# Router tail reworked: negated logits, predicated list merge, split slot transposes and extra PE matmuls

A Trainium2 kernel in raw Bass, reviewed for correctness before it was run.

## The reference

~~~python
import jax, jax.numpy as jnp
from jax import lax
import numpy as np
D_MODEL = 1024
BATCH = 1
SEQ = 512
DEPTH = 2
GRID_W = 64
CTX_LEN = 256
N_MIXERS = 2
N_MLA_LAYERS = (DEPTH + 1) // 2
N_CONV_LAYERS = DEPTH // 2
MLA_HEADS = 8
QK_NOPE = 128
QK_ROPE = 64
QK_DIM = QK_NOPE + QK_ROPE
V_DIM = 128
Q_LORA = 384
KV_LORA = 256
ROPE_FREQS = QK_ROPE // 4
ROPE_THETA = 10000.0
ATTN_SCALE = QK_DIM ** -0.5
Q_BLOCK = 128
CONV_WIDTH = 3
N_EXPERTS = 16
EC_CAPACITY = 2
D_EXPERT = 1024
EPS = 1e-6
ADA_INIT = 0.5
kernel_name = "hybrid_mla_shortconv_ecmoe_dit"
def rmsnorm(x, g):
    xf = x.astype(jnp.float32)
    y = xf * lax.rsqrt(jnp.mean(xf * xf, axis=-1, keepdims=True) + EPS)
    return (y * g.astype(jnp.float32)).astype(x.dtype)
def modulate(x, g, shift, scale):
    return rmsnorm(x, g) * (1 + scale) + shift
def adaln(cond, w, b):
    m = jax.nn.silu(cond) @ w + b
    return jnp.split(m, 6, axis=-1)
def axial_rope_angles(n):
    rows = n // GRID_W
    row = jnp.broadcast_to(jnp.arange(rows, dtype=jnp.float32)[:, None], (rows, GRID_W)).reshape(-1)
    col = jnp.broadcast_to(jnp.arange(GRID_W, dtype=jnp.float32)[None, :], (rows, GRID_W)).reshape(-1)
    inv = ROPE_THETA ** (-jnp.arange(ROPE_FREQS, dtype=jnp.float32) / ROPE_FREQS)
    return jnp.stack([row, col], axis=-1)[:, :, None] * inv
def apply_axial_rope(x, ang):
    cos = jnp.cos(ang)[None, :, None].astype(x.dtype)
    sin = jnp.sin(ang)[None, :, None].astype(x.dtype)
    xr = x.reshape(x.shape[:-1] + (2, 2, ROPE_FREQS))
    x1, x2 = xr[..., 0, :], xr[..., 1, :]
    out = jnp.stack([x1 * cos - x2 * sin, x2 * cos + x1 * sin], axis=-2)
    return out.reshape(x.shape)
def mla_queries(q_lat, q_norm, w_qb, q_gain, ang):
    b, n, _ = q_lat.shape
    q = (rmsnorm(q_lat, q_norm) @ w_qb).reshape(b, n, MLA_HEADS, QK_DIM)
    q = rmsnorm(q, q_gain)
    if ang is not None:
        q = jnp.concatenate([q[..., :QK_NOPE], apply_axial_rope(q[..., QK_NOPE:], ang)], axis=-1)
    return q
def mla_keys_values(kv_lat, k_rope, kv_norm, w_kvb, k_gain, ang):
    b, n, _ = kv_lat.shape
    kv = (rmsnorm(kv_lat, kv_norm) @ w_kvb).reshape(b, n, MLA_HEADS, QK_NOPE + V_DIM)
    k_nope, v = kv[..., :QK_NOPE], kv[..., QK_NOPE:]
    k_pe = jnp.broadcast_to(k_rope[:, :, None, :], (b, n, MLA_HEADS, QK_ROPE))
    k = rmsnorm(jnp.concatenate([k_nope, k_pe], axis=-1), k_gain)
    if ang is not None:
        k = jnp.concatenate([k[..., :QK_NOPE], apply_axial_rope(k[..., QK_NOPE:], ang)], axis=-1)
    return k, v
def attend(q, k, v):
    s = jnp.einsum('bqhd,bkhd->bhqk', q, k, preferred_element_type=jnp.float32) * ATTN_SCALE
    p = jax.nn.softmax(s, axis=-1).astype(v.dtype)
    return jnp.einsum('bhqk,bkhv->bqhv', p, v)
def latent_attention(q, k, v):
    b, n, h, d = q.shape
    nb = n // Q_BLOCK
    qb = jnp.moveaxis(q.reshape(b, nb, Q_BLOCK, h, d), 1, 0)
    o = lax.map(lambda qi: attend(qi, k, v), qb)
    return jnp.moveaxis(o, 0, 1).reshape(b, n, h * V_DIM)
def short_conv_mixer(h, w_in, conv_w, w_out):
    b_gate, c_gate, val = jnp.split(h @ w_in, 3, axis=-1)
    u = c_gate * val
    y = lax.conv_general_dilated(
        u, conv_w[:, None, :].astype(u.dtype), window_strides=(1,),
        padding=((CONV_WIDTH // 2, CONV_WIDTH // 2),),
        dimension_numbers=('NWC', 'WIO', 'NWC'), feature_group_count=D_MODEL)
    return (b_gate * y) @ w_out
def ec_moe(h, w_router, w_gate, w_up, w_down):
    b, n, d = h.shape
    cap = EC_CAPACITY * n // N_EXPERTS
    logits = jnp.einsum('bnd,de->ben', h, w_router, preferred_element_type=jnp.float32)
    aff = jax.nn.softmax(logits, axis=1)
    g, idx = lax.top_k(aff, cap)
    xs = jax.vmap(lambda hb, ib: hb[ib])(h, idx)
    a = jnp.einsum('becd,edf->becf', xs, w_gate)
    u = jnp.einsum('becd,edf->becf', xs, w_up)
    y = jnp.einsum('becf,efd->becd', jax.nn.silu(a) * u, w_down) * g[..., None].astype(h.dtype)
    return jax.vmap(lambda yb, ib: jnp.zeros((n, d), yb.dtype).at[ib.reshape(-1)].add(yb.reshape(-1, d)))(y, idx)
def setup_inputs(seed: int = 0) -> dict:
    key = jax.random.key(seed)
    ks = jax.random.split(key, 24)
    def nrm(k, shape, scale):
        return jax.random.normal(k, shape, jnp.float32) * scale
    return {
        "x": nrm(ks[0], (BATCH, SEQ, D_MODEL), 1.0),
        "c": nrm(ks[1], (BATCH, D_MODEL), 1.0),
        "ctx": nrm(ks[2], (BATCH, CTX_LEN, D_MODEL), 1.0),
        "c_ctx": nrm(ks[3], (D_MODEL,), 1.0),
        "norm_mix": 1.0 + nrm(ks[4], (DEPTH, D_MODEL), 0.1),
        "norm_ffn": 1.0 + nrm(ks[5], (DEPTH, D_MODEL), 0.1),
        "ada_w": nrm(ks[6], (DEPTH, D_MODEL, 6 * D_MODEL), ADA_INIT * D_MODEL ** -0.5),
        "ada_b": nrm(ks[7], (DEPTH, 6 * D_MODEL), 0.01),
        "mla_w_in": nrm(ks[8], (N_MLA_LAYERS, D_MODEL, Q_LORA + KV_LORA + QK_ROPE), D_MODEL ** -0.5),
        "mla_q_norm": 1.0 + nrm(ks[9], (N_MLA_LAYERS, Q_LORA), 0.1),
        "mla_w_qb": nrm(ks[10], (N_MLA_LAYERS, Q_LORA, MLA_HEADS * QK_DIM), Q_LORA ** -0.5),
        "mla_kv_norm": 1.0 + nrm(ks[11], (N_MLA_LAYERS, KV_LORA), 0.1),
        "mla_w_kvb": nrm(ks[12], (N_MLA_LAYERS, KV_LORA, MLA_HEADS * (QK_NOPE + V_DIM)), KV_LORA ** -0.5),
        "mla_q_gain": 1.0 + nrm(ks[13], (N_MLA_LAYERS, QK_DIM), 0.1),
        "mla_k_gain": 1.0 + nrm(ks[14], (N_MLA_LAYERS, QK_DIM), 0.1),
        "mla_w_out": nrm(ks[15], (N_MLA_LAYERS, MLA_HEADS * V_DIM, D_MODEL), (MLA_HEADS * V_DIM) ** -0.5),
        "conv_w_in": nrm(ks[16], (N_CONV_LAYERS, D_MODEL, 3 * D_MODEL), D_MODEL ** -0.5),
        "conv_w": nrm(ks[17], (N_CONV_LAYERS, CONV_WIDTH, D_MODEL), CONV_WIDTH ** -0.5),
        "conv_w_out": nrm(ks[18], (N_CONV_LAYERS, D_MODEL, D_MODEL), D_MODEL ** -0.5),
        "router_w": nrm(ks[19], (DEPTH, D_MODEL, N_EXPERTS), D_MODEL ** -0.5),
        "exp_w_gate": nrm(ks[20], (DEPTH, N_EXPERTS, D_MODEL, D_EXPERT), D_MODEL ** -0.5),
        "exp_w_up": nrm(ks[21], (DEPTH, N_EXPERTS, D_MODEL, D_EXPERT), D_MODEL ** -0.5),
        "exp_w_down": nrm(ks[22], (DEPTH, N_EXPERTS, D_EXPERT, D_MODEL), D_EXPERT ** -0.5),
    }
def reference(x, c, ctx, c_ctx, norm_mix, norm_ffn, ada_w, ada_b,
              mla_w_in, mla_q_norm, mla_w_qb, mla_kv_norm, mla_w_kvb, mla_q_gain, mla_k_gain, mla_w_out,
              conv_w_in, conv_w, conv_w_out, router_w, exp_w_gate, exp_w_up, exp_w_down):
    b, n, _ = x.shape
    ang = axial_rope_angles(n)
    for i in range(DEPTH):
        m = i // N_MIXERS
        sh_m, sc_m, g_m, sh_f, sc_f, g_f = adaln(c[:, None, :], ada_w[i], ada_b[i])
        ctx_live = any(j % N_MIXERS == 0 for j in range(i + 1, DEPTH))
        ctx_read_here = (i % N_MIXERS == 0)
        if ctx_live or ctx_read_here:
            csh_m, csc_m, cg_m, csh_f, csc_f, cg_f = adaln(c_ctx[None, None, :], ada_w[i], ada_b[i])
            hc = modulate(ctx, norm_mix[i], csh_m, csc_m)
        hx = modulate(x, norm_mix[i], sh_m, sc_m)
        if i % N_MIXERS == 0:
            q_lat, kv_lat, k_rope = jnp.split(hx @ mla_w_in[m], [Q_LORA, Q_LORA + KV_LORA], axis=-1)
            qx = mla_queries(q_lat, mla_q_norm[m], mla_w_qb[m], mla_q_gain[m], ang)
            kx, vx = mla_keys_values(kv_lat, k_rope, mla_kv_norm[m], mla_w_kvb[m], mla_k_gain[m], ang)
            kv_lat_c, k_rope_c = jnp.split(hc @ mla_w_in[m][:, Q_LORA:], [KV_LORA], axis=-1)
            kc, vc = mla_keys_values(kv_lat_c, k_rope_c, mla_kv_norm[m], mla_w_kvb[m], mla_k_gain[m], None)
            ox = latent_attention(qx, jnp.concatenate([kc, kx], axis=1), jnp.concatenate([vc, vx], axis=1))
            x = x + g_m * (ox @ mla_w_out[m])
            if ctx_live:
                qc = mla_queries(hc @ mla_w_in[m][:, :Q_LORA], mla_q_norm[m], mla_w_qb[m], mla_q_gain[m], None)
                oc = attend(qc, kc, vc).reshape(b, ctx.shape[1], MLA_HEADS * V_DIM)
                ctx = ctx + cg_m * (oc @ mla_w_out[m])
        else:
            x = x + g_m * short_conv_mixer(hx, conv_w_in[m], conv_w[m], conv_w_out[m])
            if ctx_live:
                ctx = ctx + cg_m * short_conv_mixer(hc, conv_w_in[m], conv_w[m], conv_w_out[m])
        x = x + g_f * ec_moe(modulate(x, norm_ffn[i], sh_f, sc_f), router_w[i], exp_w_gate[i], exp_w_up[i], exp_w_down[i])
        if ctx_live:
            ctx = ctx + cg_f * ec_moe(modulate(ctx, norm_ffn[i], csh_f, csc_f), router_w[i], exp_w_gate[i], exp_w_up[i], exp_w_down[i])
    return x
_drawn_inputs = setup_inputs
def setup_inputs(seed=0):
    import zlib
    import numpy as np
    out = dict(_drawn_inputs(seed))
    spreads = {}
    factors = {'ctx': 4.267,
     'ada_b': 3.113,
     'mla_q_norm': 8.0,
     'mla_kv_norm': 5.673,
     'mla_q_gain': 8.0,
     'mla_k_gain': 8.0,
     'norm_ffn': 4.217}
    for name, (base, spread) in spreads.items():
        noise = np.random.default_rng([zlib.crc32(name.encode()), seed]).standard_normal(out[name].shape)
        drawn = base * np.exp(spread * noise) if base else spread * noise
        out[name] = __import__('jax').numpy.asarray(drawn.astype(out[name].dtype))
    for name, factor in factors.items():
        out[name] = (out[name] * factor).astype(out[name].dtype)
    return out
~~~

## The kernel before

This version passed the check below.

Parts that the change does not touch are left out, as marked.

~~~python
from contextlib import ExitStack
import numpy as np
import concourse.bass as bass
from concourse import mybir
F32 = mybir.dt.float32
U32 = mybir.dt.uint32
ALU = mybir.AluOpType
ACT = mybir.ActivationFunctionType
AX = mybir.AxisListType
P = 128
BANK = 512
GRID_W = 64
ROPE_THETA = 10000.0
EPS = 1e-6
EC_CAPACITY = 2
class Chain:
    def __init__(self, eng, sem):
        self.eng, self.sem, self.n = eng, sem, 0
    def link(self, ins):
        self.n = self.n + 1
        ins.then_inc(self.sem, 1)
        self.eng.wait_ge(self.sem, self.n)
# ... lines 23 to 25 left out
def build(nc, x, c, ctx, c_ctx, norm_mix, norm_ffn, ada_w, ada_b, mla_w_in, mla_q_norm, mla_w_qb,
          mla_kv_norm, mla_w_kvb, mla_q_gain, mla_k_gain, mla_w_out, conv_w_in, conv_w, conv_w_out,
          router_w, exp_w_gate, exp_w_up, exp_w_down, ident_in, rope_in, tok_in, out):
    _, T, D = x.shape
    CX = ctx.shape[1]
    KEYS = CX + T
    KC = D // P
    XT, CT = T // P, CX // P
    NT = XT + CT
    QL, KVL = mla_q_norm.shape[1], mla_kv_norm.shape[1]
    QC, KVC = QL // P, KVL // P
    QK = mla_q_gain.shape[1]
    NOPE = P
    ROPE = QK - NOPE
    RF = ROPE // 4
    HEADS = mla_w_qb.shape[2] // QK
    PAIRS = HEADS // 2
    LAT = mla_w_in.shape[2]
    VD = mla_w_kvb.shape[2] // HEADS - NOPE
    E, FF = exp_w_gate.shape[1], exp_w_gate.shape[3]
    CAP = EC_CAPACITY * T // E
    SCALE = float(QK) ** -0.5
    HALF = D // 2
    SCR = KEYS // 2
    GROUP = 4 * BANK
    FIRST_TILES = [(0, 1), (1, 1), (2, 2), (4, 2), (6, 2)]
    FIRST_LOADS = len(FIRST_TILES)
    GROUPS = [((0, 0), (0, 1)), ((0, 2), (0, 3)), ((0, 4), (1, 4)), ((1, 0), (1, 1)), ((1, 2), (1, 3))]
    UNITS = (len(GROUPS) - 3) * KC // 2
    assert VD == P and D == FF == 2 * BANK and T == BANK and CAP * 2 == P and D == KC * P and LAT == QL + KVL + ROPE
    es = ExitStack()
    with es:
        def sb(name, cols, dt=F32, rows=P):
            return es.enter_context(nc.sbuf_tensor(name, [rows, cols], dt))[:, :]
        def sem(name):
            return es.enter_context(nc.semaphore(name))
        R = [sb(f"ring{n}", KC * FF) for n in range(3)]
        W = sb("work", 24576)
        PS = es.enter_context(nc.psum_tensor("ps", [P, 8, BANK], F32))
        def view(t, lo, *dims):
            n = int(np.prod(dims))
            v = t[:, lo:lo + n]
            if len(dims) == 2:
                v = v.rearrange("p (a b) -> p a b", b=dims[1])
            if len(dims) == 3:
                v = v.rearrange("p (a b c) -> p a b c", b=dims[1], c=dims[2])
            return v
        ident = sb("ident", P)
        cond_rows, vec_rows, ffn_rows = W[:, 20736:20736 + P], W[:, 20864:20864 + P], W[:, 20992:20992 + HALF]
        vec = sb("vec", P)
        ffn_vec = sb("ffn_vec", 48)
        NR, NFR = 79, 12
        V_NM, V_ADA, V_QN, V_KVN, V_GQ, V_GK, V_CONV = 0, 16, 48, 51, 53, 54, 55
        cond_T = view(sb("cond_T", KC * 32), 0, KC, 32)
        eps = sb("eps", 1)
        ones = sb("ones", 1)
        ada_part = [sb(f"ada_part{n}", BANK) for n in range(2)]
        junk = W[:, 20480:20480 + D]
        modv = [[view(sb(f"mod{L}{n}", 2 * KC * 2), 0, 2, KC, 2) for n in "mf"] for L in range(2)]
        scl = [[view(sb(f"scl{L}{n}", KC * 2), 0, KC, 2) for n in "mf"] for L in range(2)]
        gate_mix, gate_ffn = sb("gate_mix", D), sb("gate_ffn", HALF)
        router_w2 = [sb(f"router{L}", (KC + 1) * E) for L in range(2)]
        router = [view(r, 0, KC, E) for r in router_w2]
        fold = sb("fold", E)
        cst = sb("cst", 1)
        rope_cs = view(W, 23552, 2, XT * 2, 2 * RF)
        rope_gain = view(W, 22272, 2, ROPE)
        gqk = sb("gqk", 1)
        stat = sb("stat", 96)
        smal = sb("smal", 64)
        probs = sb("probs", E)
        aff = view(sb("aff", XT * E), 0, XT, E)
        affTs = [W[0:E, 18944:18944 + T], ada_part[0][0:E, :]]
        lists = [[W[0:E, lo + step * n:lo + step * n + P] for n in range(7)] for lo, step in ((19456, P), (16384, T))]
        lg_part = [W[:, 20352:20352 + P], W[:, 16384 + 7 * T:16384 + 7 * T + P]]
        row_no = sb("row_no", E, U32)
# ... lines 102 to 104 left out
        xn_dram = nc.dram_tensor("xn_rows", (T, D), F32, kind="Internal").ap()
# ... lines 106 to 142 left out
        SLOT = 4 * FF
        SLOT_AT = [(W, 0), (W, SLOT), (W, 2 * SLOT), (R[1], SLOT), (R[0], 0), (R[0], SLOT), (R[1], 0), (R[2], 0), (R[2], SLOT), (W, 20480)]
        ORDER = [list(range(10)), [7, 8, 0, 1, 2, 4, 3, 6, 5, 9]]
        SLOTS = len(SLOT_AT)
        slot_rows = [view(t, lo, 4, FF) for t, lo in SLOT_AT]
        slot_cols = [view(t, lo, KC, HALF) for t, lo in SLOT_AT]
        CONV_SLOT = {(1, 0): 6, (2, 0): 7, (0, 0): 8, (1, 1): 0, (2, 1): 1, (0, 1): 2}
        OUT_SLOT, HT1_SLOT, SUMS_SLOT = (6, 5), 3, 4
        CHUNKS = 6 * E
        SPLIT = [SLOTS, SLOTS + 1, SLOTS + 2]
# ... lines 153 to 171 left out
        SUMS_AT = SLOT_AT[SUMS_SLOT]
# ... lines 173 to 176 left out
        TRIPLES = 12
        PART = (1, 2, 0)
        LATE = ("P6", "P7", "P5", "P2", "P4", "P3")
        FIRST = [(0, "P1"), (1, "P1"), (0, "P2"), (1, "P2")]
        PRODUCTS = (FIRST + [(u, q) for u in range(2) for q in ("P6", "P7", "P5", "P4", "P3")]
# ... lines 182 to 193 left out
        STEPS = ("U2", "U3", "C22", "U4", "C11", "C21", "C12")
        EARLY_STEPS = ("C11", "U2", "U3", "C22", "U4", "C21", "C12")
        TAKES = {"P6": "U2", "P7": "U3", "P5": "U4", "P2": "C11", "P4": "C21", "P3": "C12"}
# ... lines 197 to 253 left out
        ADA_BANK = 2
        KV_DONE, KR_DONE, CTX_DONE, KR_TURNED, LAT_DONE, CTX_KR_TURNED = (QC + KVC + n for n in range(6))
        WIN_CUTS = (0, 2, 4, KC)
        KR_COPIED, KV_SQ, CTX_SQ, KRAW_X, CTX_KR_COPIED, KRAW_CTX = QC + 1, QC + KVC + 1, QC + KVC + 2, QC + KVC + 3, QC + KVC + 4, QC + KVC + 5
        X_TAKEN = QC + KVC
        Q_ADDED, X_ADDED, X_ROOTS, CTX_TAKEN, CTX_ADDED, CTX_ROOTS = (X_TAKEN + n for n in (2, 3, 4, 5, 6, 7))
        MODULATED = XT
        UNITS_IN = [2, 0, 0, 1, 5]
        UNIT_AT = [sum(UNITS_IN[:n]) for n in range(len(UNITS_IN))]
        GATE_AT = UNITS_IN[0]
        UNIT_BANK = [6, 7, 7] + [7, 6, 7, 7, 7]
        PT_PARTS = [(4, [(0, 0), (0, 1), (0, 2), (0, 3)]), (5, [(0, 4), (0, 5), (1, 4), (1, 5)]),
                    (6, [(1, 0), (1, 1), (1, 2), (1, 3)])]
        assert sum(UNITS_IN) == UNITS == len(UNIT_BANK)
        PART_AT = {(0, 0): 0, (0, 1): 1, (0, 2): 2, (1, 0): 6, (1, 1): 7}
# ... lines 269 to 284 left out
        MOD_BANK = [None, 3, 4, 1, 4]
        GATE_BANKS = [None, (0, 1), None, None, (3, 6)]
        GATE_BANK = 5
        block = es.enter_context(nc.Block())
        @block.sync
        def _(sp):
            sp.dma_start(cond_rows[0:KC, :], c.rearrange("a (k p) -> (a k) p", p=P)).then_inc(cond_in, 16)
            sp.dma_start(cond_rows[KC:2 * KC, :], c_ctx.rearrange("(k p) -> k p", p=P)).then_inc(cond_in, 16)
            sp.dma_start(ident, ident_in).then_inc(cond_in, 16)
            x_rows = x[0].rearrange("(t p) d -> p t d", p=P)
            for h in range(2):
# ... lines 296 to 326 left out
            def load_mix_bias(L):
                sp.dma_start(gate_mix, ada_b[L:L + 1, 2 * D:3 * D].to_broadcast([P, D])).then_inc(misc_in, 16)
            def load_ffn_bias(L):
                for h in range(2):
# ... lines 331 to 349 left out
            for h in range(2):
                sp.dma_start(rope_gain[:, h, :], (mla_q_gain, mla_k_gain)[h][:, NOPE:QK].to_broadcast([P, ROPE])).then_inc(misc_in, 16)
                for m in range(2):
                    sp.dma_start(rope_cs[:, m, :, :].rearrange("p (t h) f -> p t h f", h=2)[:, :, h, :],
# ... lines 354 to 414 left out
            sp.wait_ge(pv_done, HEADS)
            sp.dma_start(acc, x[0].rearrange("(t p) d -> p t d", p=P)).then_inc(xres_in, 16)
            sp.wait_ge(krs_ready, PAIRS)
            for n in (2, 3, 4, 5, 9):
# ... lines 419 to 464 left out
            for t in range(XT):
                sp.wait_ge(added[1], XT * (E - 1) + t + 1)
                sp.dma_start(out_rows[t * P:(t + 1) * P, :], acc[:, t, :]).then_inc(out_stored, 16)
            sp.wait_ge(out_stored, 16 * XT)
        @block.tensor
        def _(pe):
# ... lines 471 to 518 left out
            pe.wait_ge(silu_c, 1)
            tr(PS[:, 7, 0:2 * KC], cond_rows[0:2 * KC, :], ident[0:2 * KC, 0:2 * KC]).then_inc(setup_T, 1)
            def x_T(t):
                pe.wait_ge(xn_in, t + 1)
# ... lines 523 to 556 left out
            Q_PARTS, KV_PARTS = range(QC), range(QC, QC + KVC)
# ... lines 558 to 611 left out
            def unit(n):
# ... lines 613 to 622 left out
                if n >= UNIT_AT[PAIRS]:
                    pe.wait_ge(oT_ready, 2 * PAIRS - 2)
                    pe.wait_ge(unit_added, n - 1 if n == UNIT_AT[PAIRS] + 1 else n)
                ada_slices(UNIT_BANK[n], ada_buf[n % 2], 2 * unit_of(n)[1], True, True).then_inc(unit_mm, 1)
            def project(n, s, units):
                b = 7 - s % 2
                if s % 2:
                    if n >= 1:
                        pe.wait_ge(oT_ready, 2 * n - 2)
                        wait(pe, pT_a, 8 * (n - 1) + 2 * (min(s, 7) // 2))
                    wait(pe, proj_a, 5 * n + s // 2)
                else:
# ... lines 635 to 684 left out
            def pair(i):
# ... lines 686 to 688 left out
                def scores(t):
                    if t == 0:
                        pe.wait_ge(trn_a, 4 * i + 4)
                        pe.wait_ge(trn_d, 4 * i + 4)
                        pe.wait_ge(ada_out, FIRST_LOADS - 1 + max(i, 2))
                    for j in range(2):
                        wait(pe, exp_done, 8 * i + 2 * t - 1 + j)
# ... lines 696 to 703 left out
                def probs_T(t):
                    for n, (b, parts) in enumerate(PT_PARTS):
                        pe.wait_ge(p_norm, 8 * i + 2 * t + 1 + max(j for j, q in parts))
                        if n == 1:
                            wait(pe, pT_d, 4 * i + t)
# ... lines 709 to 807 left out
            def mixer_out(L):
# ... lines 809 to 815 left out
                def product(t, h, ks):
                    if ks[0] == 0:
                        if t >= 2 and h == 0:
                            pe.wait_ge(sq, XT * L + t - 1)
                        if L == 0 and t == 0 and h == 1:
                            pe.wait_ge(out_half_in, 16)
# ... lines 822 to 838 left out
                def logits(t, h):
                    pe.wait_ge((xT_a, xT_d)[h][L], t + 1)
                    if h == 0:
                        pe.wait_ge(cst_ok, 3 * L + 3)
                        if 1 <= t < XT - 1:
                            pe.wait_ge(lg_neg, XT * L + t)
                    for q in range(4):
                        k = 4 * h + q
# ... lines 847 to 850 left out
                def fold_logits(t):
                    pe.wait_ge(part_ok, XT * L + t + 1)
                    if t >= 1:
                        pe.wait_ge(lg_neg, XT * L + t)
                    mm(PS[:, 6, 2 * P:2 * P + E], lg_part[L], fold, start=True, stop=True).then_inc(lg_done, 1)
                def constant():
                    for q in range(4):
                        for h in range(2):
                            k = 4 * h + q
                            last = mm(PS[32 * q:32 * q + 32, 6, 3 * P:3 * P + 1], router_w2[L][:, k * E:(k + 2) * E],
                                      modv[L][1][:, 0, k, 0:1], start=h == 0, stop=h == 1)
                    last.then_inc(cst_ps, 1)
                def fold_constant():
                    pe.wait_ge(cst_ok, 3 * L + 1)
                    mm(PS[:, 6, 2 * P + E:2 * P + 2 * E], cst.to_broadcast([P, P]), fold, start=True, stop=True).then_inc(cst_ps, 1)
                def gates_T(t):
                    pe.wait_ge(lg_aff, XT * L + t + 1)
                    if t >= 1:
                        pe.wait_ge(affT_sb[L], t)
                    tr(PS[0:E, 7, 0:P], aff[:, t, :], ident).then_inc(affT_ps, 1)
                def tile(t):
                    product(t, 0, range(0, 4))
                    if t == 0:
                        constant()
                    else:
                        rows(t - 1, 1)
                    product(t, 0, range(4, 8))
                    if t == 0:
# ... lines 879 to 916 left out
                fold_logits(3)
                gates_T(2)
                gates_T(3)
                if L == 0:
                    pe.wait_ge(pT_a, 8 * PAIRS)
                    pe.wait_ge(pT_d, XT * PAIRS)
                    pe.wait_ge(unit_added, UNITS)
                    pe.wait_ge(sq, XT)
                    ada_collect(PAIRS - 1)
                    ada_collect(PAIRS)
                else:
                    gate_sum(1, gate_mix, GATE_BANK)
                pe.wait_ge(slots_f, L + 1)
                tr(PS[:, 7, 0:E], lists[L][3], ident[0:E, 0:E])
                tr(PS[:, 7, E:2 * E], lists[L][4], ident[0:E, 0:E]).then_inc(slots_T, 1)
            def experts(L):
                def rows_T(e):
                    pe.wait_ge((xs_in0, xs_in1)[e % 2][L], 16 * (e // 2) + 16)
                    if e >= 1:
                        pe.wait_ge(xs_mod[L], e + 1)
                    if e >= 2:
                        pe.wait_ge(y_ok[L], e - 1)
                    for q in range(4):
                        last = tr(PS[:, 2, q * P:(q + 1) * P], quarter(xs, q), ident)
                    last.then_inc(xs_T[L], 1)
                def halves(bank, lhsT, n0):
                    for j in range(2):
# ... lines 944 to 996 left out
                for t in range(XT):
                    pe.wait_ge(added[L], XT * (E - 1) + max(t - 1, 0))
                    for h in range(2):
                        last = mm(PS[:, 4 + 2 * (t % 2) + h, :], pick[64 * h:64 * h + 64, t * P:(t + 1) * P],
# ... lines 1001 to 1065 left out
        def _(act):
# ... lines 1067 to 1072 left out
            for t in range(XT):
# ... lines 1074 to 1076 left out
                own.link(f(junk_in, rows_in[:, j, :], ACT.Square, accum_out=stat[:, j:j + 1]))
                f(stat[:, 8 + j:9 + j], stat[:, j:j + 1], ACT.Sqrt, bias=eps, scale=1.0 / D).then_inc(std_in, 1)
            def raw_T(t):
                act.wait_ge(inT, 2 * t + 1)
# ... lines 1081 to 1093 left out
            for j in range(CT):
                own.link(f(junk_in, rows_in[:, j, :], ACT.Square, accum_out=stat[:, j:j + 1]))
            f(stat[:, 8:8 + CT], stat[:, 0:CT], ACT.Sqrt, bias=eps, scale=1.0 / D).then_inc(std_in, 1)
            first_rows(FIRST_LOADS - 1)
            for m in range(QC):
# ... lines 1099 to 1110 left out
            act.wait_ge(ssq_done, 1)
            f(stat[:, 40:40 + XT], PS[:, 1, 0:XT], ACT.Sqrt, bias=eps, scale=1.0 / QL).then_inc(std_in, 1)
            f(stat[:, 44:44 + XT], PS[:, 1, XT:2 * XT], ACT.Sqrt, bias=eps, scale=1.0 / KVL).then_inc(std_in, 1)
            act.wait_ge(lat_done, LAT_DONE)
            f(kr_cols[1], PS[:, 3, 0:P], ACT.Copy).then_inc(lat_a, 1)
            act.wait_ge(ssq_done, 2)
            f(stat[:, 48:48 + CT], PS[:, 0, 0:CT], ACT.Sqrt, bias=eps, scale=1.0 / KVL).then_inc(std_in, 1)
            def square_kr(j):
                own.link(f(junk_in[:, 0:ROPE], kraw[:, j, :], ACT.Square, accum_out=stat[:, 32 + j:33 + j]))
# ... lines 1120 to 1125 left out
            def take(n, s):
# ... lines 1127 to 1129 left out
                dst = qtok[:, s, :] if s < XT else kvtoks[n % 2][:, s - XT, :]
                f(dst, PS[:, 6, 0:dst.shape[1]], ACT.Copy, scale=stat[:, r_of(s):r_of(s) + 1]).then_inc(proj_a, 1)
            def square_q(n, m):
                act.wait_ge(proj_a, 5 * n + 1 + m)
# ... lines 1134 to 1142 left out
            def root(n):
                act.wait_ge(ss_ready, 4 * n + 4)
                f(smal[:, 32:52], smal[:, 0:20], ACT.Sqrt, bias=eps, scale=1.0 / QK).then_inc(std_ready, 1)
            def take_T(n, g):
                act.wait_ge(trn, 8 * n + g + 1)
# ... lines 1148 to 1156 left out
            def pair(i):
# ... lines 1158 to 1166 left out
                def exponent(t, j):
# ... lines 1168 to 1170 left out
                    f(prob[:, j, :].rearrange("p (a b) -> p a b", a=2), PS[:, 2 * j:2 * j + 2, 0:SCR], ACT.Exp,
                      bias=stat[:, 64 + j:65 + j], scale=smal[:, 44 + 2 * t + j:45 + 2 * t + j],
                      accum_out=stat[:, 68 + j:69 + j]).then_inc(exp_done, 1)
                for t in range(XT):
                    if t >= 1:
# ... lines 1176 to 1222 left out
            def router_part(L):
                def deviation(t):
                    act.wait_ge(x_new[L], nth(t, 1))
                    own.link(f(PS[:, 2 * (t % 2):2 * (t % 2) + 2, :], acc[:, t, :].rearrange("p (a b) -> p a b", a=2), ACT.Square,
                               accum_out=stat[:, t:t + 1]))
                    f(stat[:, 8 + t:9 + t], stat[:, t:t + 1], ACT.Sqrt, bias=eps, scale=1.0 / D).then_inc(sq, 1)
                    f(stat[:, 95:96], eps, ACT.Exp)
                def take_xT(t):
                    act.wait_ge(xT_ps, 2 * XT * L + nth(t, 0))
                    if t >= 1:
                        act.wait_ge(part_ps[L], min(t, 2))
                    f(xT[L][:, 0:HALF], PS[:, 4, :], ACT.Copy).then_inc(xT_a[L], 1)
                def store_xn(t):
                    act.wait_ge(r_ok, XT * L + t + 1)
                    if t >= 1:
                        act.wait_ge((xn_st1, xn_st0)[t % 2][L], 16 * ((t + 1) // 2))
                    f(xnt[L], acc[:, t, :], ACT.Copy, scale=stat[:, 8 + t:9 + t]).then_inc(xn_ready, 1)
                    act.wait_ge(xn_ready, XT * L + t + 1)
                    act.dma_start(xn_dram[t * P:(t + 1) * P, :], xnt[L]).then_inc((xn_st0, xn_st1)[t % 2][L], 16)
                def exponent(t):
                    act.wait_ge(lg_neg, XT * L + t + 1)
                    f(probs, lg, ACT.Exp, accum_out=stat[:, 17:18]).then_inc(lg_exp, 1)
                f(stat[:, 95:96], eps, ACT.Sqrt)
                take_xT(0)
                deviation(0)
                for t in range(XT - 1):
                    exponent(t)
                    if t < 2:
                        store_xn(t)
                    f(stat[:, (95, 95, 94)[t]:(95, 95, 94)[t] + 1], eps, ACT.Sqrt)
                    if t <= 1:
                        take_xT(t + 1)
                    if t == 1:
                        take_xT(3)
# ... lines 1257 to 1273 left out
            for t in range(XT):
                act.wait_ge(added[0], XT * (E - 1) + t + 1)
                own.link(f(junk, acc[:, t, :], ACT.Square, accum_out=stat[:, t:t + 1]))
                f(stat[:, 8 + t:9 + t], stat[:, t:t + 1], ACT.Sqrt, bias=eps, scale=1.0 / D).then_inc(x_final, 1)
            for half in range(2):
                for g in range(KC // 2, KC):
                    act.wait_ge(inT, 12 + 4 * half + g // 2 + 1)
                    f(hT1[:, g, half * T // 2:(half + 1) * T // 2], PS[:, 4 * half + g // 2, (g % 2) * T // 2:(g % 2 + 1) * T // 2],
                      ACT.Identity, bias=modv[1][0][:, 0, g, 0:1], scale=scl[1][0][:, g, 0:1]).then_inc(inT_a, 1)
            for u in range(TRIPLES):
                act.wait_ge(conv_mm, product_no(u, "P1"))
# ... lines 1285 to 1287 left out
            act.wait_ge(z_ready, KC)
            router_part(1)
            experts(1)
        @block.vector
        def _(dve):
            v = nc.vector
            own = Chain(dve, dve_step)
            v.memset(cond_T, 0.0).then_inc(consts, 1)
            v.memset(eps, EPS).then_inc(consts, 1)
            v.memset(ones, 1.0)
            dve.wait_ge(consts, 1)
            dve.wait_ge(cond_in, 48)
            v.tensor_reduce(fold, ident.rearrange("p (g r) -> p r g", g=4)[:, 0:E, :], AX.X, ALU.add)
            for L in range(2):
                v.memset(router_w2[L][:, KC * E:(KC + 1) * E], 0.0)
            dve.wait_ge(setup_T, 1)
            v.tensor_copy(cond_T[:, :, 0:2], PS[:, 7, 0:2 * KC].rearrange("p (r k) -> p k r", r=2)).then_inc(setup_out, 1)
            def normalize_rows(j, n):
                dve.wait_ge(std_in, n)
                own.link(v.reciprocal(stat[:, 8 + j:9 + j], stat[:, 8 + j:9 + j]))
                v.tensor_scalar(rows_in[:, j, :], rows_in[:, j, :], stat[:, 8 + j:9 + j], None, ALU.mult).then_inc(xn_in, 1)
            def raw_T(t):
                dve.wait_ge(inT, 2 * t + 2)
                v.tensor_copy(hT[:, 4:8, CX + t * P:CX + (t + 1) * P], PS[:, (2 * t + 1) % 6, :].rearrange("p (a b) -> p a b", a=4)
                              ).then_inc(inT_d, 1)
# ... lines 1313 to 1327 left out
            def first_mod(u):
# ... lines 1329 to 1332 left out
                v.tensor_tensor(modv[0][0][:, :, ks, :],
                                PS[:, 7, 3 * P:3 * P + 64 * nk].rearrange("p (n k r) -> p n k r", n=2, k=nk)[:, :, :, 0:2],
                                bias, ALU.add).then_inc(ada_out, 1)
                dve.wait_ge(ada_out, u + 1)
                v.scalar_tensor_tensor(out=scl[0][0][:, ks, :], in0=modv[0][0][:, 1, ks, :], scalar=1.0,
# ... lines 1338 to 1452 left out
            def take(n, s):
                dve.wait_ge(proj, 10 * n + s + 1)
                dst = qtok[:, s, :] if s < XT else kvtoks[n % 2][:, s - XT, :]
                if n == 0:
                    dve.wait_ge(lat_d, r_wait(s))
                v.tensor_scalar(dst, PS[:, 7, 0:dst.shape[1]], stat[:, r_of(s):r_of(s) + 1], None, ALU.mult).then_inc(proj_d, 1)
            def add_part(k, half):
                cols = slice(half * GROUP // 2, (half + 1) * GROUP // 2)
# ... lines 1461 to 1498 left out
            def sum_q(n, m):
                dve.wait_ge(sq_ready, 4 * n + m + 1)
                v.tensor_reduce(smal[:, 12 + 4 * m:16 + 4 * m], sqq, AX.X, ALU.add).then_inc(ss_ready, 1)
            def turn_q(n):
                dve.wait_ge(sq_ready, 4 * n + 2)
                v.tensor_tensor(qr, qr, rope_gain[:, 0:1, :].to_broadcast([P, 8, ROPE]), ALU.mult).then_inc(qg_ready, 1)
                dve.wait_ge(qg_ready, n + 1)
                q5 = qr.rearrange("p t (a b f) -> p t a b f", a=2, b=2)
# ... lines 1507 to 1510 left out
                own.link(v.tensor_tensor(t8[1], q5[:, :, :, 1, :], c8[1], ALU.mult))
                v.tensor_tensor(o5[:, :, :, 0, :], t8[0], t8[1], ALU.subtract).then_inc(qrot_d, 1)
            def sum_k(n, m):
                ss = smal[:, 6 * m:6 * m + 6]
                dve.wait_ge(sq_ready, 4 * n + 3 + m)
                own.link(v.tensor_reduce(ss, sqk, AX.X, ALU.add))
                v.tensor_tensor(ss.rearrange("p (t h) -> p t h", h=2), ss.rearrange("p (t h) -> p t h", h=2),
                                stat[:, 32 + 3 * m:35 + 3 * m].unsqueeze(2).to_broadcast([P, 3, 2]), ALU.add).then_inc(ss_ready, 1)
            def scale(n):
                dve.wait_ge(std_ready, n + 1)
                v.reciprocal(smal[:, 32:52], smal[:, 32:52]).then_inc(rk_ready, 1)
                dve.wait_ge(rk_ready, n + 1)
                kk = kvtoks[n % 2].rearrange("p t (h n) -> p (t h) n", h=2)[:, :, 0:NOPE]
                v.tensor_tensor(kk, kk, smal[:, 32:44].unsqueeze(2).to_broadcast([P, 2 * NT, NOPE]), ALU.mult).then_inc(kn_ready, 1)
            def scale_q():
                own.link(v.tensor_scalar(smal[:, 52:60], smal[:, 44:52], -SCALE, None, ALU.mult))
# ... lines 1527 to 1538 left out
            def pair(i):
                u = UNIT_AT[i + 1]
                ahead = i + 1 < PAIRS
                def norm(t, j):
                    dve.wait_ge(exp_done, 8 * i + 2 * t + j + 1)
                    own.link(v.reciprocal(stat[:, 70 + j:71 + j], stat[:, 68 + j:69 + j]))
                    v.tensor_scalar(prob[:, j, :], prob[:, j, :], stat[:, 70 + j:71 + j], None, ALU.mult).then_inc(p_norm, 1)
                def top(t, j):
                    if j == 0:
# ... lines 1548 to 1623 left out
            sum_k(0, 1)
            scale(0)
            for g in (3, 5, 7):
                take_T(0, g)
            scale_q()
            for n in range(2):
                add_unit(n)
            for i in range(PAIRS):
                pair(i)
            def router_part(L):
                A = scl[L][1]
                affT = affTs[L]
                rows_v, rows_f, rows_d, slots_i, slots_v, tops, numbers = lists[L]
                rows_m = slots_v
                top_v = [tops[:, n * CAP:(n + 1) * CAP] for n in range(2)]
                top_i = [numbers[:, n * CAP:(n + 1) * CAP].bitcast(U32) for n in range(2)]
                def add_mix(t, h):
                    cols = slice(h * HALF, (h + 1) * HALF)
                    row, prod = acc[:, t, cols], PS[:, 2 * (t % 2) + h, :]
                    dve.wait_ge(mo_done[L], nth(t, h))
                    if L == 0:
                        own.link(v.tensor_tensor(mo_tmp, prod, gate_mix[:, cols], ALU.mult))
                        if t == 0 and h == 0:
                            dve.wait_ge(xres_in, 16)
                        prod = mo_tmp
                    v.tensor_tensor(row, prod, row, ALU.add).then_inc(x_new[L], 1)
                def root(t):
                    dve.wait_ge(sq, XT * L + t + 1)
                    v.reciprocal(stat[:, 8 + t:9 + t], stat[:, 8 + t:9 + t]).then_inc(r_ok, 1)
                def take_xT(t):
                    dve.wait_ge(xT_ps, 2 * XT * L + nth(t, 1))
                    v.tensor_copy(xT[L][:, HALF:D], PS[:, 5, :]).then_inc(xT_d[L], 1)
                def take_parts(t):
                    dve.wait_ge(part_ps[L], t + 1)
                    v.tensor_copy(lg_part[L], parts_at(t)).then_inc(part_ok, 1)
                def gates(t):
                    dve.wait_ge(lg_done, XT * L + t + 1)
                    dve.wait_ge(r_ok, XT * L + t + 1)
                    own.link(v.scalar_tensor_tensor(out=lg, in0=PS[:, 6, 2 * P:2 * P + E], scalar=stat[:, 8 + t:9 + t], in1=lg_const,
                                                    op0=ALU.mult, op1=ALU.add))
                    own.link(v.tensor_reduce(stat[:, 16:17], lg, AX.X, ALU.max))
                    v.tensor_scalar(lg, lg, stat[:, 16:17], None, ALU.subtract).then_inc(lg_neg, 1)
                def weigh(t):
                    dve.wait_ge(lg_exp, XT * L + t + 1)
                    own.link(v.reciprocal(stat[:, 19:20], stat[:, 17:18]))
                    v.tensor_scalar(aff[:, t, :], probs, stat[:, 19:20], None, ALU.mult).then_inc(lg_aff, 1)
                def take_gates(t):
                    dve.wait_ge(affT_ps, XT * L + t + 1)
                    v.tensor_copy(affT[:, t * P:(t + 1) * P], PS[0:E, 7, 0:P]).then_inc(affT_sb[L], 1)
                def best(n, r0, r1):
                    if r0 == 0:
                        dve.wait_ge(affT_sb[L], 2 * n + 2)
                    now = affT[:, n * 2 * P:(n + 1) * 2 * P]
                    for r in range(r0, r1):
                        top = top_v[n][:, 8 * r:8 * r + 8]
                        own.link(v.max(top, now))
                        own.link(v.max_index(top_i[n][:, 8 * r:8 * r + 8], top, now))
                        if r < CAP // 8 - 1:
                            own.link(v.match_replace(now, top, now, -1.0))
                def pair_of(t):
                    return t.rearrange("p (a b) -> p a b", a=2)
                dve.wait_ge(cst_ps, 2 * L + 1)
                v.tensor_copy(cst, PS[:, 6, 3 * P:3 * P + 1]).then_inc(cst_ok, 1)
                v.tensor_tensor(router[L], router[L], A[:, :, 0:1].to_broadcast([P, KC, E]), ALU.mult).then_inc(cst_ok, 1)
                def chain(t):
                    take_parts(t)
                    gates(t)
                    weigh(t)
                    take_gates(t)
                add_mix(0, 0)
                dve.wait_ge(cst_ps, 2 * L + 2)
                v.tensor_copy(lg_const, PS[:, 6, 2 * P + E:2 * P + 2 * E]).then_inc(cst_ok, 1)
                add_mix(0, 1)
                take_xT(0)
# ... lines 1698 to 1713 left out
                best(0, 6, 7)
                gates(2)
                add_mix(3, 1)
                own.link(v.max(top_v[0][:, CAP - 8:CAP], affT[:, 0:2 * P]))
                weigh(2)
                take_xT(3)
                v.max_index(top_i[0][:, CAP - 8:CAP], top_v[0][:, CAP - 8:CAP], affT[:, 0:2 * P])
                take_parts(3)
                root(3)
                gates(3)
                take_gates(2)
                rev = slice(CAP - 1, None, -1)
                v.tensor_copy(pair_of(rows_v), top_v[0][:, rev].unsqueeze(1).to_broadcast([E, 2, CAP]))
                for h in range(2):
                    last = v.tensor_scalar(rows_f[:, h * CAP:(h + 1) * CAP], top_i[0][:, rev], 2.0, float(h), ALU.mult, ALU.add)
                weigh(3)
                take_gates(3)
                best(1, 0, CAP // 8)
                for h in range(2):
                    v.tensor_scalar(slots_i[:, h * CAP:(h + 1) * CAP], top_i[1], 2.0, float(4 * P + h), ALU.mult, ALU.add)
                late = top_v[1].unsqueeze(1).to_broadcast([E, 2, CAP])
                own.link(v.tensor_tensor(pair_of(rows_m), pair_of(rows_v), late, ALU.is_ge))
                own.link(v.tensor_tensor(rows_d, rows_f, slots_i, ALU.subtract))
                own.link(v.tensor_tensor(rows_d, rows_d, rows_m, ALU.mult))
                v.tensor_tensor(pair_of(slots_v), pair_of(rows_v), late, ALU.max)
                own.link(v.tensor_tensor(slots_i, slots_i, rows_d, ALU.add))
                dve.sem_inc(slots_f, 1)
                dve.wait_ge(slots_T, L + 1)
                v.tensor_copy(row_no, PS[:, 7, 0:E]).then_inc(slots_ready, 1)
                v.tensor_copy(row_f, PS[:, 7, 0:E])
                v.tensor_copy(gate_e, PS[:, 7, E:2 * E])
                if L == 1:
                    dve.wait_ge(misc_in, 16 * 14)
                    dve.wait_ge(gate_mm, 2)
                    own.link(v.tensor_tensor(gate_ffn, PS[:, GATE_BANK, :], gate_ffn, ALU.add))
                if L == 0:
                    ada_take(PAIRS - 1)
                    ada_take(PAIRS)
                    dve.wait_ge(mod_ready, FIRST_LOADS + 3)
            def experts(L):
                A, B = scl[L][1], modv[L][1]
                def modulate(e, s):
                    dve.wait_ge(xs_T[L], e + 1)
                    a = A[:, :, 0].rearrange("p (h q) -> p q h", h=2)
                    b = B[:, 0, :, 0].rearrange("p (h q) -> p q h", h=2)
                    rows_m = xsT[:, s, :].rearrange("p (q h m) -> p q h m", q=4, h=2)
                    rows_s = PS[:, 2, :].rearrange("p (q h m) -> p q h m", q=4, h=2)
                    for part in (slice(0, 2), slice(2, 4)) if e == 0 else (slice(0, 4),):
# ... lines 1762 to 1765 left out
                def pick_rows(e):
                    if e == 0:
                        dve.wait_ge(tok_ok[L], 16 * 2)
                    else:
                        dve.wait_ge(spread[L], 2 * e)
                    v.tensor_scalar(pick, tok_ids, row_f[:, e:e + 1], None, ALU.is_equal).then_inc(pick_ok[L], 1)
                def add_rows(e, r):
                    dve.wait_ge(spread[L], 2 * e + r + 1)
# ... lines 1774 to 1800 left out
            def normalize(t):
                dve.wait_ge(x_final, t + 1)
                own.link(v.reciprocal(stat[:, 8 + t:9 + t], stat[:, 8 + t:9 + t]))
                v.tensor_scalar(xnc[:, t, :], acc[:, t, :], stat[:, 8 + t:9 + t], None, ALU.mult).then_inc(xn_in, 1)
            router_part(0)
            experts(0)
# ... lines 1807 to 1812 left out
            def weight_sums(u):
# ... lines 1814 to 1821 left out
                own.link(v.tensor_tensor(S2, S1, A11, ALU.subtract))
                v.tensor_tensor(S4, A12, S2, ALU.subtract).then_inc(w_summed, 1)
            def row_sums():
                T1, T2, T4 = h_sums
                lo, hi, t0, t1 = slice(0, KC // 2), slice(KC // 2, KC), slice(0, T // 2), slice(T // 2, T)
                dve.wait_ge(inT_d, MODULATED + 2 * KC + 4)
                v.tensor_tensor(T1, hT1[:, lo, t1], hT1[:, lo, t0], ALU.subtract).then_inc(h_summed, 1)
                dve.wait_ge(inT_a, 3 * KC // 2)
                dve.wait_ge(h_summed, 1)
                v.tensor_tensor(T2, hT1[:, hi, t1], T1, ALU.subtract).then_inc(h_summed, 1)
                v.tensor_tensor(hT1[:, lo, t1], hT1[:, hi, t1], hT1[:, lo, t1], ALU.subtract).then_inc(h_summed, 1)
                dve.wait_ge(h_summed, 2)
                v.tensor_tensor(T4, hT1[:, hi, t0], T2, ALU.subtract).then_inc(h_summed, 1)
            def taps(u, half):
                n = tiles_of(u)[half]
# ... lines 1837 to 1914 left out
        def _(pool):
# ... lines 1916 to 1934 left out
            def experts(L):
# ... lines 1936 to 1944 left out
                pool.wait_ge(xn_st1[L], 16 * XT // 2)
                pool.wait_ge(slots_ready, L + 1)
                for e in range(E):
                    gather(e)
# ... lines 1949 to 1961 left out
_INS = ["x", "c", "ctx", "c_ctx", "norm_mix", "norm_ffn", "ada_w", "ada_b", "mla_w_in", "mla_q_norm", "mla_w_qb",
# ... lines 1963 to 1970 left out
def kernel(**inputs):
# ... lines 1972 to 1979 left out
    for name, a in host.items():
        arrays[f"in_{name}_dram"] = a
        args.append(nc.dram_tensor(f"in_{name}_dram", a.shape, mybir.dt.from_np(a.dtype), kind="ExternalInput").ap())
    args.append(nc.dram_tensor("out_0_dram", host["x"].shape, F32, kind="ExternalOutput").ap())
# ... lines 1984 to 1987 left out
~~~

## The change

The change shortens the serial tail of each layer's router. Logits are produced with their sign flipped, so that one min-reduction gives the bias for the exponential and the separate subtraction goes away. The two half-lists are merged on plain token numbers with a predicated copy, and the "times two plus half" numbering moves into the PSUM evacuation. The row numbers are transposed and handed to the gather before the gate values are ready, and dummy matmuls keep the PE clock up while DVE finishes the selection.

~~~diff
--- before.py
+++ after.py
@@ -76,9 +76,9 @@
         ffn_vec = sb("ffn_vec", 48)
         NR, NFR = 79, 12
         V_NM, V_ADA, V_QN, V_KVN, V_GQ, V_GK, V_CONV = 0, 16, 48, 51, 53, 54, 55
         cond_T = view(sb("cond_T", KC * 32), 0, KC, 32)
-        eps = sb("eps", 1)
+        eps, half_no = sb("eps", 1), sb("half_no", 1)
         ones = sb("ones", 1)
         ada_part = [sb(f"ada_part{n}", BANK) for n in range(2)]
         junk = W[:, 20480:20480 + D]
         modv = [[view(sb(f"mod{L}{n}", 2 * KC * 2), 0, 2, KC, 2) for n in "mf"] for L in range(2)]
@@ -862,8 +862,11 @@
                     last.then_inc(cst_ps, 1)
                 def fold_constant():
                     pe.wait_ge(cst_ok, 3 * L + 1)
                     mm(PS[:, 6, 2 * P + E:2 * P + 2 * E], cst.to_broadcast([P, P]), fold, start=True, stop=True).then_inc(cst_ps, 1)
+                def keep_clock(n):
+                    for _ in range(n):
+                        mm(PS[:, 2, :], ident, acc[:, 0, 0:BANK], start=True, stop=True)
                 def gates_T(t):
                     pe.wait_ge(lg_aff, XT * L + t + 1)
                     if t >= 1:
                         pe.wait_ge(affT_sb[L], t)
@@ -925,11 +928,14 @@
                     ada_collect(PAIRS - 1)
                     ada_collect(PAIRS)
                 else:
                     gate_sum(1, gate_mix, GATE_BANK)
-                pe.wait_ge(slots_f, L + 1)
-                tr(PS[:, 7, 0:E], lists[L][3], ident[0:E, 0:E])
-                tr(PS[:, 7, E:2 * E], lists[L][4], ident[0:E, 0:E]).then_inc(slots_T, 1)
+                pe.wait_ge(sq, XT * (L + 1))
+                keep_clock((4, 8)[L])
+                for n in range(2):
+                    pe.wait_ge(slots_f, 2 * L + n + 1)
+                    tr(PS[:, 7, n * E:(n + 1) * E], lists[L][3 + n], ident[0:E, 0:E]).then_inc(slots_T, 1)
+                keep_clock(4)
             def experts(L):
                 def rows_T(e):
                     pe.wait_ge((xs_in0, xs_in1)[e % 2][L], 16 * (e // 2) + 16)
                     if e >= 1:
@@ -1240,9 +1246,9 @@
                     act.wait_ge(xn_ready, XT * L + t + 1)
                     act.dma_start(xn_dram[t * P:(t + 1) * P, :], xnt[L]).then_inc((xn_st0, xn_st1)[t % 2][L], 16)
                 def exponent(t):
                     act.wait_ge(lg_neg, XT * L + t + 1)
-                    f(probs, lg, ACT.Exp, accum_out=stat[:, 17:18]).then_inc(lg_exp, 1)
+                    f(probs, lg, ACT.Exp, bias=stat[:, 16:17], scale=-1.0, accum_out=stat[:, 17:18]).then_inc(lg_exp, 1)
                 f(stat[:, 95:96], eps, ACT.Sqrt)
                 take_xT(0)
                 deviation(0)
                 for t in range(XT - 1):
@@ -1296,9 +1302,12 @@
             v.memset(eps, EPS).then_inc(consts, 1)
             v.memset(ones, 1.0)
             dve.wait_ge(consts, 1)
             dve.wait_ge(cond_in, 48)
-            v.tensor_reduce(fold, ident.rearrange("p (g r) -> p r g", g=4)[:, 0:E, :], AX.X, ALU.add)
+            own.link(v.tensor_reduce(fold, ident.rearrange("p (g r) -> p r g", g=4)[:, 0:E, :], AX.X, ALU.add))
+            v.tensor_scalar(fold, fold, -1.0, None, ALU.mult)
+            v.memset(half_no[0:P // 2, :], 0.0)
+            v.memset(half_no[P // 2:P, :], 1.0)
             for L in range(2):
                 v.memset(router_w2[L][:, KC * E:(KC + 1) * E], 0.0)
             dve.wait_ge(setup_T, 1)
             v.tensor_copy(cond_T[:, :, 0:2], PS[:, 7, 0:2 * KC].rearrange("p (r k) -> p k r", r=2)).then_inc(setup_out, 1)
@@ -1633,9 +1642,9 @@
             def router_part(L):
                 A = scl[L][1]
                 affT = affTs[L]
                 rows_v, rows_f, rows_d, slots_i, slots_v, tops, numbers = lists[L]
-                rows_m = slots_v
+                rows_m = rows_d
                 top_v = [tops[:, n * CAP:(n + 1) * CAP] for n in range(2)]
                 top_i = [numbers[:, n * CAP:(n + 1) * CAP].bitcast(U32) for n in range(2)]
                 def add_mix(t, h):
                     cols = slice(h * HALF, (h + 1) * HALF)
@@ -1660,10 +1669,9 @@
                     dve.wait_ge(lg_done, XT * L + t + 1)
                     dve.wait_ge(r_ok, XT * L + t + 1)
                     own.link(v.scalar_tensor_tensor(out=lg, in0=PS[:, 6, 2 * P:2 * P + E], scalar=stat[:, 8 + t:9 + t], in1=lg_const,
                                                     op0=ALU.mult, op1=ALU.add))
-                    own.link(v.tensor_reduce(stat[:, 16:17], lg, AX.X, ALU.max))
-                    v.tensor_scalar(lg, lg, stat[:, 16:17], None, ALU.subtract).then_inc(lg_neg, 1)
+                    v.tensor_reduce(stat[:, 16:17], lg, AX.X, ALU.min).then_inc(lg_neg, 1)
                 def weigh(t):
                     dve.wait_ge(lg_exp, XT * L + t + 1)
                     own.link(v.reciprocal(stat[:, 19:20], stat[:, 17:18]))
                     v.tensor_scalar(aff[:, t, :], probs, stat[:, 19:20], None, ALU.mult).then_inc(lg_aff, 1)
@@ -1681,8 +1689,10 @@
                         if r < CAP // 8 - 1:
                             own.link(v.match_replace(now, top, now, -1.0))
                 def pair_of(t):
                     return t.rearrange("p (a b) -> p a b", a=2)
+                def twice(t):
+                    return t.unsqueeze(1).to_broadcast([E, 2, CAP])
                 dve.wait_ge(cst_ps, 2 * L + 1)
                 v.tensor_copy(cst, PS[:, 6, 3 * P:3 * P + 1]).then_inc(cst_ok, 1)
                 v.tensor_tensor(router[L], router[L], A[:, :, 0:1].to_broadcast([P, KC, E]), ALU.mult).then_inc(cst_ok, 1)
                 def chain(t):
@@ -1722,26 +1732,22 @@
                 root(3)
                 gates(3)
                 take_gates(2)
                 rev = slice(CAP - 1, None, -1)
-                v.tensor_copy(pair_of(rows_v), top_v[0][:, rev].unsqueeze(1).to_broadcast([E, 2, CAP]))
-                for h in range(2):
-                    last = v.tensor_scalar(rows_f[:, h * CAP:(h + 1) * CAP], top_i[0][:, rev], 2.0, float(h), ALU.mult, ALU.add)
+                v.tensor_copy(rows_v[:, 0:CAP], top_v[0][:, rev])
+                v.tensor_copy(rows_f[:, 0:CAP], top_i[0][:, rev])
                 weigh(3)
                 take_gates(3)
                 best(1, 0, CAP // 8)
-                for h in range(2):
-                    v.tensor_scalar(slots_i[:, h * CAP:(h + 1) * CAP], top_i[1], 2.0, float(4 * P + h), ALU.mult, ALU.add)
-                late = top_v[1].unsqueeze(1).to_broadcast([E, 2, CAP])
-                own.link(v.tensor_tensor(pair_of(rows_m), pair_of(rows_v), late, ALU.is_ge))
-                own.link(v.tensor_tensor(rows_d, rows_f, slots_i, ALU.subtract))
-                own.link(v.tensor_tensor(rows_d, rows_d, rows_m, ALU.mult))
-                v.tensor_tensor(pair_of(slots_v), pair_of(rows_v), late, ALU.max)
-                own.link(v.tensor_tensor(slots_i, slots_i, rows_d, ALU.add))
-                dve.sem_inc(slots_f, 1)
-                dve.wait_ge(slots_T, L + 1)
-                v.tensor_copy(row_no, PS[:, 7, 0:E]).then_inc(slots_ready, 1)
-                v.tensor_copy(row_f, PS[:, 7, 0:E])
+                late, early = top_v[1], rows_v[:, 0:CAP]
+                v.tensor_scalar(pair_of(slots_i), twice(top_i[1]), float(2 * P), None, ALU.add)
+                own.link(v.tensor_tensor(rows_m[:, 0:CAP], early, late, ALU.is_ge))
+                v.copy_predicated(pair_of(slots_i), twice(rows_m[:, 0:CAP].bitcast(U32)), twice(rows_f[:, 0:CAP])).then_inc(slots_f, 1)
+                v.tensor_tensor(pair_of(slots_v), twice(early), twice(late), ALU.max).then_inc(slots_f, 1)
+                dve.wait_ge(slots_T, 2 * L + 1)
+                v.tensor_scalar(row_no, PS[:, 7, 0:E], 2.0, half_no, ALU.mult, ALU.add).then_inc(slots_ready, 1)
+                v.tensor_scalar(row_f, PS[:, 7, 0:E], 2.0, half_no, ALU.mult, ALU.add)
+                dve.wait_ge(slots_T, 2 * L + 2)
                 v.tensor_copy(gate_e, PS[:, 7, E:2 * E])
                 if L == 1:
                     dve.wait_ge(misc_in, 16 * 14)
                     dve.wait_ge(gate_mm, 2)
~~~

## The check

The check is the build for the chip, then a run in the instruction-level simulator with its race detector on. The run must end, and the outputs must be finite and agree with the reference within bounds. The ways it can end:

A. it passes
B. a data race: two accesses to the same memory (SBUF, PSUM or DRAM) that nothing orders, a PSUM bank conflict among them
C. a semaphore race: a wait that different increments can meet, or an increment or clear that is not ordered with a wait and can change what the wait sees
D. deadlock or hang: instructions wait on each other for ever, whether the build finds the cycle, the simulator stops, or the run times out
E. NaN or inf turns up in an output or on the way
F. wrong values: finite, but they differ from the reference by more than the check allows
G. a read of memory that was never written or still holds another tile's data, or an access out of bounds
H. the build refuses the kernel: no space, an operand or instruction that the hardware rules do not allow, or a check of the builder such as low-precision accumulation
I. the chip stops the program with an error

## The review, before the run

**Highest risk: PSUM bank 7 at the end of `router_part`.**
- Before the change, both transposes into `PS[:, 7, 0:2E]` finished before the single `slots_T` increment, so DVE read a quiet bank.
- Now each transpose has its own increment: `tr(PS[:, 7, n * E:(n + 1) * E], ...).then_inc(slots_T, 1)`.
- DVE waits for `slots_T, 2 * L + 1` and then reads `PS[:, 7, 0:E]` twice, for `row_no` and `row_f`. It waits for `2 * L + 2` only before `gate_e`.
- The second transpose waits for `slots_f, 2 * L + 2`. DVE raises that on the `ALU.max` instruction, which it issues before either read.
- So nothing orders PE's write of columns 16..31 against DVE's reads of columns 0..15. They share one bank and all four quadrants.
- The columns are disjoint, but the Trainium skill's PSUM page says a TensorE write and a VectorE read in one bank and quadrant collide whichever columns they touch.
- Overlap is likely. The max covers 128 elements per lane and can finish around the time of the first transpose, so the second follows at once while DVE starts reading.
- The older code orders such cases by bank. `logits` waits for `cst_ok, 3 * L + 3`, whose last increment is the `lg_const` copy out of bank 6. `fold_logits` waits for `part_ok` and `lg_neg`. The new split has no such edge.

**`keep_clock` on bank 2.**
- The last other users are `add_mix(3, 0)`, which reads it, and `deviation(3)`, which writes it.
- `pe.wait_ge(sq, XT * (L + 1))` covers both, because `deviation` waits for `x_new`.
- The wait cannot deadlock. `gates_T(3)` needs `lg_aff`, and `root(3)` has already waited for the same `sq` value.
- Visible `ada_collect` and gate banks here are 1, 3, 4, 5 and 6. The next visible bank 2 write is `rows_T`, on PE itself.
- The matmuls read `acc[:, 0, 0:BANK]`. The next writer is `add_rows`, which waits for `spread[L]` from later PE work.

**Counts.**
- `slots_f` and `slots_T` each gain two per layer. The waits are 1, 2 for L=0 and 3, 4 for L=1.
- Each has one producer, in program order. `slots_ready` stays at one per layer, and so does the Pool wait.
- `lg_neg` is still one per tile, now on the min-reduction after the linked write of `lg`.

**Softmax.**
- `fold` is -1 for both the logits and the constant, so `lg` is the negated logit.
- `scale=-1.0` with `bias=stat[:, 16:17]` gives exp(logit - max).
- ACT now reads column 16. In the visible order, `weigh(t)` waits for `lg_exp` before the next `gates` rewrites it.

**Merge.**
- `slots_i` starts as index + 256. `copy_predicated` replaces it with `rows_f` where early >= late.
- The mask is 1.0 or 0.0 viewed as U32, so nonzero means take. `own.link` on the comparison also covers the earlier write of `slots_i`.
- `rows_m` aliases `rows_d`, which has no other use left.
- After the transpose, partition p is h*64+j. `half_no` is 0 below 64 and 1 above, so 2*slot+h equals the old number, up to 1023 and exact in fp32.

**Initialisation and operands.**
- Only the first 64 columns of `rows_v`, `rows_f` and `rows_m` are written, and only those are read.
- `half_no` is written at setup, long before its read and with many linked instructions between.
- The `row_no` and `row_f` evacuations each have one PSUM input and an SBUF pointer scalar.
- `copy_predicated` is the only instruction new to the visible code. Its three shapes agree at [16, 2, 64].

**Least trust:** the two DVE reads of `PS[:, 7, 0:E]` placed between the two `slots_T` waits.

A 0.20, B 0.70, C 0.02, D 0.01, E 0.01, F 0.02, G 0.01, H 0.02, I 0.01

Forecast: B

## The result

The version failed with a data race.

~~~text
PsumBankConflict: PSUM bank conflict (core 0): DVE READ(ps) and the earlier PE WRITE(ps) both use PSUM bank 7, partitions 0-31, and nothing orders them: the earlier instruction is PE instruction #1165 and engine DVE is only synchronized with PE instructions through #1164. Two engines may not access one 2048-byte PSUM bank within the same 32-partition quadrant at the same time, reads included and whether or not their bytes overlap (here partitions 0-127 on PE and 0-127 on DVE): the bank is one single-ported RAM per partition and the hardware does not arbitrate. On trn2 the NEFF runs to completion and NRT reports TRAINIUM_NC_ERROR_TYPE_PSUM_COLLISION (NRT_EXEC_COMPLETED_WITH_ERR, code 1004), a colliding read can return corrupted data and a colliding Activation or DVE write is mostly dropped; measured for every pairing of a PE write, an Activation read or write and a DVE read or write in one block, clean across quadrants and across banks. Order the two with a semaphore wait, or put them on different banks. (neuron-cc's scheduler fences such pairs, in a pass concourse does not run; Tile serializes the accesses to each PSUM bank.)
Prior Instruction I-2236 :  PE Matmult wait:S[slots_f]>=2 out=[dt.float32@ps_set+3600:[[4096, 128], [1, 16]]] in=[dt.float32@ident_set:[[128, 16], [1, 16]], dt.float32@work_set+19968:[[24576, 16], [1, 128]]] start_tensor_calc=True stop_tensor_calc=True is_transpose=True tile_size=(32, 128) tile_position=(0, 0)  update:S[slots_T]++1
Current Instruction I-7321 : DVE TensorScalarPtr wait:S[slots_T]>=1 out=[dt.uint32@row_no_set:[[16, 128], [1, 16]]] in=[dt.float32@ps_set+3584:[[4096, 128], [1, 16]], 2, dt.float32@half_no_set:[[1, 128], [1, 1]]] op0=AluOpType.mult reverse0=False op1=AluOpType.add reverse1=False apply_transpose=False is_tensor_scalar_addr=False is_scalar_tensor_tensor=False is_tensor_tensor_scan=False negate_second_output=False  update:S[slots_ready]++1
~~~

## The repair

A later version passed the same check. Against the failing version:

~~~diff
--- before.py
+++ after.py
@@ -927,19 +927,19 @@
                     pe.wait_ge(sq, XT)
                     ada_collect(PAIRS - 1)
                     ada_collect(PAIRS)
                 else:
                     gate_sum(1, gate_mix, GATE_BANK)
                 pe.wait_ge(sq, XT * (L + 1))
                 keep_clock((4, 8)[L])
                 for n in range(2):
                     pe.wait_ge(slots_f, 2 * L + n + 1)
-                    tr(PS[:, 7, n * E:(n + 1) * E], lists[L][3 + n], ident[0:E, 0:E]).then_inc(slots_T, 1)
+                    tr(PS[:, (7, 0)[n], 0:E], lists[L][3 + n], ident[0:E, 0:E]).then_inc(slots_T, 1)
                 keep_clock(4)
             def experts(L):
                 def rows_T(e):
                     pe.wait_ge((xs_in0, xs_in1)[e % 2][L], 16 * (e // 2) + 16)
                     if e >= 1:
                         pe.wait_ge(xs_mod[L], e + 1)
                     if e >= 2:
                         pe.wait_ge(y_ok[L], e - 1)
                     for q in range(4):
@@ -1741,19 +1741,19 @@
                 late, early = top_v[1], rows_v[:, 0:CAP]
                 v.tensor_scalar(pair_of(slots_i), twice(top_i[1]), float(2 * P), None, ALU.add)
                 own.link(v.tensor_tensor(rows_m[:, 0:CAP], early, late, ALU.is_ge))
                 v.copy_predicated(pair_of(slots_i), twice(rows_m[:, 0:CAP].bitcast(U32)), twice(rows_f[:, 0:CAP])).then_inc(slots_f, 1)
                 v.tensor_tensor(pair_of(slots_v), twice(early), twice(late), ALU.max).then_inc(slots_f, 1)
                 dve.wait_ge(slots_T, 2 * L + 1)
                 v.tensor_scalar(row_no, PS[:, 7, 0:E], 2.0, half_no, ALU.mult, ALU.add).then_inc(slots_ready, 1)
                 v.tensor_scalar(row_f, PS[:, 7, 0:E], 2.0, half_no, ALU.mult, ALU.add)
                 dve.wait_ge(slots_T, 2 * L + 2)
-                v.tensor_copy(gate_e, PS[:, 7, E:2 * E])
+                v.tensor_copy(gate_e, PS[:, 0, 0:E])
                 if L == 1:
                     dve.wait_ge(misc_in, 16 * 14)
                     dve.wait_ge(gate_mm, 2)
                     own.link(v.tensor_tensor(gate_ffn, PS[:, GATE_BANK, :], gate_ffn, ALU.add))
                 if L == 0:
                     ada_take(PAIRS - 1)
                     ada_take(PAIRS)
                     dve.wait_ge(mod_ready, FIRST_LOADS + 3)
             def experts(L):
~~~

## Which parts matter

Each of these was run through the same check:

- only the part of the repair at lines 936 to 936 (from `tr(PS[:, 7, n * E:(n + 1) * E], lists[L][3 + n], ident[0:E, 0:E]).then`) of the failing version: gave wrong values ("output 0 (1, 512, 1024): relative error 2.019e+00 (under 2e-2 is asked for); farthest at (0, 169, 960): -257.34405517578125 for 15.635395050048828")
- only the part of the repair at lines 1750 to 1750 (from `v.tensor_copy(gate_e, PS[:, 7, E:2 * E])`) of the failing version: failed with a data race, as before

## Why

**The fault.** Two transposes write different columns of PSUM bank 7. The change gave each its own semaphore step:

`tr(PS[:, 7, n * E:(n + 1) * E], lists[L][3 + n], ident[0:E, 0:E]).then_inc(slots_T, 1)`

DVE then reads the first result as soon as the first step arrives. Its wait is `dve.wait_ge(slots_T, 2 * L + 1)`, and the read is `v.tensor_scalar(row_no, PS[:, 7, 0:E], 2.0, half_no, ALU.mult, ALU.add)`.

**What allows the second transpose.** It waits for `slots_f` at `2 * L + 2`. That step sits on the `ALU.max` instruction, which stands before DVE's wait on `slots_T` in DVE's stream. PE may therefore write columns 16 to 31 while DVE reads columns 0 to 15. DVE's wait for `2 * L + 2` comes only before `gate_e`.

**The message, decoded.**
- The PE output is at `ps_set+3600`. Bank 7 starts at 7 * 512 = 3584, so this is column 16, the n = 1 transpose. Its wait is `slots_f>=2`, which makes it L = 0.
- The DVE input is at `ps_set+3584` and its wait is `slots_T>=1`, which makes it the `row_no` instruction of the same layer.
- The PE write is instruction #1165, and DVE is synchronized only through #1164. A wait for one step covers the first transpose and not the second.
- The bytes are disjoint, but the rule concerns the bank within a 32-partition quadrant.

The `row_f` read follows under the same wait, so by the same reasoning it has the same gap. The report names only the first pair.

The old code had no such gap. Both transposes finished before the one `slots_T` step, and DVE waited for that step.

**The repair.** The transpose line becomes `tr(PS[:, (7, 0)[n], 0:E], ...)`, and `gate_e` becomes `v.tensor_copy(gate_e, PS[:, 0, 0:E])`.

The transpose line removes the race. While DVE reads bank 7, the second transpose writes bank 0, and `keep_clock(4)` after it writes bank 2. This cures the fault rather than silencing the check, because in the lines shown no PE write to bank 7 is left beside those reads. The Trainium skill's PSUM page reports different banks running clean.

The `gate_e` line is needed for the values, not for the race. The runs of the parts decide this:
- With only the transpose line, the race was gone and the output was wrong, with relative error 2.019e+00. `gate_e` still read columns 16 to 31 of bank 7, where the gates no longer were.
- With only the `gate_e` line, the data race stayed.

Bank 0 is a workable choice in the lines shown. `deviation` uses banks 0 and 1 for even tiles, and `pe.wait_ge(sq, XT * (L + 1))` waits for it. The full repair passed.

The sign flip of the logits, the predicated merge, `half_no` and `keep_clock` have no part in the failure. The repair leaves them untouched and passes.

Waiting for `2 * L + 2` before the `row_no` read would also order the pair, at the cost of the early hand-off to the gather. That is not run.

**Not settled.** No run shows whether, or for how long, the two accesses overlap in time. No run shows what `gate_e` read from bank 7 in the half repair. The failing run stopped at L = 0, so the same pair at L = 1 follows from the code alone.

## On a chip

Yes, when the two accesses overlap in time: the Trainium skill's PSUM page says the hardware does not arbitrate, raises PSUM_COLLISION with status 1004, disjoint columns included, and that colliding reads mostly return wrong data. Here the values at risk are `row_no` and `row_f`; a damaged `row_no` could gather wrong rows. Whether the timing on a chip makes them overlap is not shown.

## The review in hindsight

The review was right, and named the pair of instructions that the tool reported. The deciding step was to ask what releases the second transpose: "DVE raises that on the `ALU.max` instruction, which it issues before either read." With that, no edge from DVE's reads back to PE remained.

It also judged the pair by bank and quadrant and did not let the disjoint columns close the question. It compared the new code with the old single `slots_T` step, which showed what ordering had been lost.

One step rests on less than the rest. "Overlap is likely" is a guess about durations with no measured time behind it. The verdict did not need it, since the tool objects to missing order.

## What to carry to other kernels

When one semaphore step that covered several PSUM writes is split into one step per write, list for every early read which later writes to the same bank are still free to run. Disjoint columns do not help, because the conflict is per bank and 32-partition quadrant. Follow the release of the later write back to its increment: if the reader issues that increment before its read, that wait does not hold the write back until the read is done. If a result moves to another bank to cure this, move its reader too, since moving the writer alone gave wrong values here, and check the new bank's other users in the same way.
